# A change to a kernel

A Trainium2 kernel in Tile. Each change is traced through the code before it is run; then its result is given, and at the end why.

## The inputs

From the reference program:

~~~python
D_MODEL = 1024
BATCH = 1
SEQ = 512
DEPTH = 2
N_A = DEPTH // 2
N_B = DEPTH - N_A
N_VRES = max(N_A - 1, 0)
HEAD_DIM = 64
N_HEADS = D_MODEL // HEAD_DIM
D_FF = 4 * D_MODEL
DECAY_LORA = 64
AAA_LORA = 64
MV_LORA = 32
GATE_LORA = 160
Q_BLOCK = 128
N_MOD = 6
NORM_EPS = 1e-6
GN_EPS = 64e-5
L2_EPS = 1e-12
DEPTH_2 = 1
DN_HEADS = 8
DN_HEAD_DIM = 128
DN_WIDTH = DN_HEADS * DN_HEAD_DIM
CONV_K = 5
CHUNK = 64
MLA_HEADS = 8
Q_LORA = 512
KV_LORA = 256
NOPE_DIM = 128
ROPE_DIM = 64
V_DIM = 128
QK_DIM = NOPE_DIM + ROPE_DIM
MLA_WIDTH = MLA_HEADS * V_DIM
ROPE_THETA = 10000.0
N_EXPERTS = 16
CAPACITY_FACTOR = 2
D_EXPERT = 1024
N_BRANCHES = 2
EPS = 1e-6
IN_SPLITS = (3 * DN_WIDTH,
             DN_WIDTH,
             2 * DN_HEADS,
             2 * DN_HEADS,
             Q_LORA,
             KV_LORA,
             ROPE_DIM,
             N_BRANCHES * D_MODEL)
N_IN = sum(IN_SPLITS)
_drawn_inputs = setup_inputs
def setup_inputs(seed=0):
    out = dict(first_inputs(seed))
    for name, value in second_inputs(seed + 1).items():
        if name != "x":
            out[name + "_2"] = value
    return out
def setup_inputs(seed=0):
    import zlib
    import numpy as np
    out = dict(_drawn_inputs(seed))
    spreads = {}
    factors = {'rw_w1': 8.0,
     'rw_w2': 8.0,
     'rw_kk': 5.01,
     'rw_ka': 4.448,
     'rw_lnw': 4.926,
     'rw_lnb': 8.0,
     'kv_norm_g': 8.0,
     'kv_mod_b': 8.0,
     'kv_kg': 8.0,
     'fx_qg': 8.0,
     'final_g': 2.766,
     'b_mod_2': 3.941,
     'g_mix_2': 5.59,
     'a_log_2': 2.767,
     'dn_o_gain_2': 7.481,
     'q_gain_2': 8.0,
     'w_uq_2': 4.487,
     'kv_gain_2': 8.0,
     'g_ffn_2': 4.936}
    for name, (base, spread) in spreads.items():
        noise = np.random.default_rng([zlib.crc32(name.encode()), seed]).standard_normal(out[name].shape)
        drawn = base * np.exp(spread * noise) if base else spread * noise
        out[name] = __import__('jax').numpy.asarray(drawn.astype(out[name].dtype))
    for name, factor in factors.items():
        out[name] = (out[name] * factor).astype(out[name].dtype)
    return out
~~~

## The kernel

This version passes the check below. Parts that the changes do not touch are left out, as marked.

~~~python
import contextlib
import itertools
import numpy as _np
import concourse.bass as bass
import concourse.bacc as _bacc
import concourse.tile as _tile
from concourse import mybir
from concourse.bass_utils import run_bass_kernel_spmd as _run
F32 = mybir.dt.float32
F32R = mybir.dt.float32r
I32 = mybir.dt.int32
AF = mybir.ActivationFunctionType
OP = mybir.AluOpType
AX = mybir.AxisListType
PSUM = bass.MemoryType.PSUM
DRAM = bass.MemoryType.DRAM
D = 1024
T = 512
KT = 8
NF = 23
NS = 24
NG = 12
PL = 2
# ... lines 24 to 34 stand in the diff
def _consts():
    c = {}
    i = _np.arange(128)
    c["ident"] = _np.eye(128)
    c["ones"] = _np.ones((128, 128))
    s, t = (i % 64)[:, None], _np.arange(64)[None, :]
    c["gmask"] = _np.concatenate([s < t, s <= t], 1)
    s1 = _np.tile((_np.arange(512) % 64 != 0)[None], (128, 1))
    for nh in (1, 2):
        hs, sl = _np.zeros((128, 2, 32)), _np.zeros((128, 8, nh))
        for hd in range(nh):
            for a in range(2):
                for b in (0, 16):
                    hs[hd * 64:hd * 64 + 128 // nh, a, nh * a + hd + b] = 1
                    for j in range(4):
                        sl[32 * j + nh * a + hd + b, 4 * a + j, hd] = 1
        c[f"hsum{nh}"], c[f"hsel{nh}"] = hs.reshape(128, 64), sl.reshape(128, 8 * nh)
    c["part"] = _np.stack([i % 32 >= 16, _np.where(i % 32 < 16, 1, -1)], 1)
    s2 = _np.concatenate([_np.zeros((128, 384)), _np.where(i[None, :] <= i[:, None], 0.0, -1e30)], 1)
    c["bo2"] = i[:, None] // 64 == _np.arange(2)[None]
    c["modsel"] = (i[:, None] % 32 == i[None, :] % 32) * 1.0
    c["le"] = i[:, None] <= i[None, :]
    c["lt"] = i[:, None] < i[None, :]
    c["ge"] = i[:, None] >= i[None, :]
    c["gt"] = i[:, None] > i[None, :]
    c["qscale"] = _np.where(i[:, None] % 16 == 0, 128.0 ** -0.5, 1.0)
    c["invf"] = (10000.0 ** (-(i % 32) / 32.0))[:, None]
    rot = _np.zeros((128, 128))
    for m in range(128):
        rot[m + 32 if m % 64 < 32 else m - 32, m] = -1.0 if m % 64 < 32 else 1.0
    c["rot"] = rot
    c["iota64"] = _np.tile(_np.arange(1, 65)[None], (128, 1))
    vals = [1e-6, 64e-5, 4e-6, 1e-12]
    c["eps"] = _np.tile(_np.array(vals)[None], (128, 1))
    out, off, o = [], {}, 0
    for k in _LASTING + [k for k in c if k not in _LASTING]:
        v = c[k].astype(_np.float32)
        out.append(v)
        off[k] = (o, v.shape[1])
        o += v.shape[1]
    masks = _np.stack([s1, s2]).astype(_np.float32)
    return _np.ascontiguousarray(_np.concatenate(out, 1)), off, masks
_LASTING = ["ident", "ones", "modsel", "iota64", "eps"]
_COLS = [
    ("c", 8), ("c_2", 8), ("mod_b", 96), ("norm_mix_g", 16), ("norm_mlp_g", 16),
# ... lines 80 to 99 left out
class K:
    def __init__(self, tc, nc, A, coff, poff):
        self.tc, self.nc, self.A = tc, nc, A
# ... lines 103 to 106 left out
        self.loads = []
# ... lines 108 to 111 left out
    def s(self, dt=F32, shape=None):
        if self.fs:
            return self.fp.tile([128, 512], dt, name=self.nm("f"), tag="f")
        return self.sp.tile([128, 512] if shape is None else shape, dt, name=self.nm("s"), tag="s")
    def psr(self):
        return self.bank("b")
    def ps(self):
        return self.bank("f" if self.fb else "b")
# ... lines 120 to 136 left out
    def wsplit(self, src, shape, lo_eng=None):
# ... lines 138 to 141 left out
        for sl, ap in src:
            self.loads.append(nc.sync.dma_start(raw[:, :, sl], ap).ins)
# ... lines 144 to 163 left out
    def dense_fm(self, W, h, n0, n1, use, kt0=0):
        self.dense_cols(W, h, [[(c, min(128, n1 - c))] for c in range(n0, n1, 128)], use, kt0)
    def dense_cols(self, W, h, tiles, use, kt0=0, pre=(), first=0):
# ... lines 167 to 170 left out
        for n, (m0, m1) in enumerate(zip(m0s, m0s[1:])):
            grp = tiles[m0:m1]
            runs, ms, o = [], [], 0
            for t in grp:
                ms.append((o, sum(w for _, w in t)))
# ... lines 176 to 181 left out
            late = m0 and self.hold
# ... lines 183 to 193 left out
            pts = [self.ps() for _ in ms]
# ... lines 195 to 200 left out
            for i, pt in enumerate(pts):
                use(m0 + i, pt)
    def dense_tm(self, W, h, n0, n1, use):
        self.dense_tmc(W, h, [[(c, 512)] for c in range(n0, n1, 512)], use)
    def dense_tmc(self, W, h, blocks, use):
# ... lines 206 to 208 left out
        for cb, runs in enumerate(blocks):
            pts = [self.ps() for _ in range(4)]
            ks = self.wel // 512
            for k0 in range(0, nk, ks):
                src, o = [], 0
                kn = min(ks, nk - k0)
                for c, cw in runs:
                    src.append((slice(o, o + cw), W[k0 * 128:(k0 + kn) * 128, c:c + cw].rearrange("(k p) n -> p k n", p=128)))
                    o += cw
                hi, lo = self.wsplit(src, [128, kn, w])
                for k in range(kn):
                    for tt in range(4):
                        a, b = h[k0 + k]
                        at, bt = a[:, tt * 128:tt * 128 + 128], b[:, tt * 128:tt * 128 + 128]
                        nc.tensor.matmul(pts[tt][:, :w], at, hi[:, k], start=(k0 + k == 0), stop=False)
                        nc.tensor.matmul(pts[tt][:, :w], at, lo[:, k], start=False, stop=False)
                        nc.tensor.matmul(pts[tt][:, :w], bt, hi[:, k], start=False, stop=(k0 + k == nk - 1))
            for tt in range(4):
                use(cb, tt, pts[tt])
    def headsum(self, pss, sqs, a, nh):
        for j, sq in enumerate(sqs):
            self.nc.tensor.matmul(pss[32 * j:32 * j + 32], self.cst(f"hsum{nh}")[:, a * 32:a * 32 + 32], sq,
                                  start=(a == 0), stop=(a == 1), skip_group_check=True)
# ... lines 232 to 250 left out
    def mod_setup(self):
        nc = self.nc
        self.crep = {}
        for n in ("c", "c_2"):
            ca = self.mp.tile([128, 8], F32, name=self.nm("ca"))
            nc.scalar.activation(ca, self.col(n, 0, 8), AF.Silu)
# ... lines 257 to 259 left out
    def mod_gen(self, jobs):
        nc = self.nc
        steps = [(job, hb, kh, j) for job in jobs for hb in range(2) for kh in range(2) for j in (0, 2)]
        def load(i):
            (_, W, v, _, _), hb, kh, j = steps[i]
            raw = self.mq.tile([128, 2, 512], F32, name=self.nm("mr"), tag="mr", bufs=4)
            r0, c0 = kh * 512 + j * 128, v * 1024 + hb * 512
            nc.sync.dma_start(raw, W[r0:r0 + 256, c0:c0 + 512].rearrange("(k p) n -> p k n", p=128))
            return raw
        held = [load(i) for i in range(3)]
        for i, ((cn, W, v, bias, out), hb, kh, j) in enumerate(steps):
            if i + 3 < len(steps):
                held.append(load(i + 3))
# ... lines 273 to 277 left out
            for d in range(2):
                q = slice(32 * (j + d), 32 * (j + d) + 32)
                nc.tensor.matmul(pt[q], self.crep[cn][:, kh * 4 + j + d, :], raw[:, d],
                                 start=(kh == 0), stop=(kh == 1), skip_group_check=True)
# ... lines 282 to 290 left out
    def mod_vgen(self, jobs):
        nc = self.nc
        steps = [(job, hb, k) for job in jobs for hb in range(2) for k in range(0, 8, 2)]
        def load(i):
            (_, W, v, _, _), hb, k = steps[i]
            raw = self.mq.tile([128, 2, 512], F32, name=self.nm("mr"), tag="mr", bufs=4)
            c0 = v * 1024 + hb * 512
            nc.sync.dma_start(raw, W[k * 128:k * 128 + 256, c0:c0 + 512].rearrange("(k p) n -> p k n", p=128))
            return raw
        held = [load(i) for i in range(3)]
        for i, ((cn, W, v, bias, out), hb, k) in enumerate(steps):
            if i + 3 < len(steps):
                held.append(load(i + 3))
# ... lines 304 to 306 left out
            for d in range(2):
                c = self.crep[cn][:, k + d, 0:1]
# ... lines 309 to 312 left out
            if hb and k == 6:
                pt = self.bank("m")
                a3 = acc.rearrange("p h (m i) -> p (h m) i", i=128)
                for j in range(4):
                    q = slice(32 * j, 32 * j + 32)
                    nc.tensor.matmul(pt[q, 0:256], self.cst("ones")[:, 0:32], a3[:, :, q], start=True, stop=True,
                                     skip_group_check=True)
# ... lines 320 to 330 left out
    def sumsq(self, xT, w=None):
        nc = self.nc
        accs, terms = [], []
        for k, x in enumerate(xT):
            sq = self.s()
            if k == len(xT) - PL and w is None:
                self.norm_table()
            if w is None:
# ... lines 339 to 374 left out
    def norm_mod(self, xT, rstd, G, sh, new=None):
        nc = self.nc
        out, ts, hs = [], [], []
        for k in range(len(xT) + 2):
            if k < len(xT):
                t = self.s()
                nc.vector.scalar_tensor_tensor(t, xT[k], G[:, k:k + 1], rstd, op0=OP.mult, op1=OP.mult)
# ... lines 382 to 402 left out
    def mod_pgen(self, job):
        nc = self.nc
        cn, W, v, bias, out = job
        held = []
        for i in range(8):
            r0, c0 = i % 4 * 256, v * 1024 + i // 4 * 512
            raw = self.s(), self.s()
            for d in range(2):
                nc.sync.dma_start(raw[d], W[r0 + d * 128:r0 + d * 128 + 128, c0:c0 + 512])
# ... lines 412 to 414 left out
        for i in range(8):
            raw, pt = held.pop(0), pts[i // 4]
            for d in range(2):
                g = 2 * (i % 2) + d
                nc.tensor.matmul(pt[32 * g:32 * g + 32], self.crep[cn][:, 2 * (i % 4) + d, :], raw[d], start=(i % 4 < 2),
                                 stop=(i % 4 > 1), skip_group_check=True)
            yield
        po = self.ps()
        for i, pt in enumerate(pts):
            tp = self.s()
            nc.vector.transpose(tp, pt)
            nc.tensor.matmul(po[:, i * 16:i * 16 + 16], self.cst("modsel"), tp[:, 0:512:32], start=(i == 0), stop=(i == 1),
                             skip_group_check=True)
# ... lines 428 to 431 left out
    def rwkv(self, x_dram, G, sh, gt, xT):
        nc, tc, A = self.nc, self.tc, self.A
# ... lines 434 to 437 left out
        for k in range(KT):
            t = self.s()
            nc.vector.scalar_tensor_tensor(t, xT[k], G[:, k:k + 1], rstd, op0=OP.mult, op1=OP.mult)
# ... lines 441 to 457 left out
        for k in range(KT):
            xw, xa = mix(1, k), mix(4, k)
            nc.tensor.matmul(pwa[0:64], wa[:, k, 0:64], xw, start=(k == 0), stop=(k == 7), skip_group_check=True)
            nc.tensor.matmul(pwa[64:128], wa[:, k, 64:128], xa, start=(k == 0), stop=(k == 7), skip_group_check=True)
# ... lines 462 to 501 left out
        V = [[None, None] for _ in range(4)]
# ... lines 503 to 536 left out
        AR = [[None, None] for _ in range(8)]
        BK = [[None, None] for _ in range(8)]
        pbon = self.ps()
        held = []
# ... lines 541 to 545 left out
        def sum_bonus(p, prod):
            for tt in range(4):
                nc.tensor.matmul(pbon[:, tt * 16 + 2 * p:tt * 16 + 2 * p + 2], prod[:, tt * 128:tt * 128 + 128],
                                 self.cst("bo2"), start=(p == 0 and tt == 0), stop=(p == 7 and tt == 3),
                                 skip_group_check=True)
        def make_r(p, pt):
# ... lines 552 to 556 left out
            W = self.wp.tile([128, 8, 65], F32, name=self.nm("W"), tag="w65")
# ... lines 558 to 595 left out
        with tc.tile_pool(name="rwb", bufs=2, side="right", reuse_waits="tile") as bp:
# ... lines 597 to 604 left out
            def prepare(hf):
# ... lines 606 to 609 left out
                for p in range(8):
# ... lines 611 to 614 left out
                    for ci in range(4):
                        cs = slice(ci * 128, ci * 128 + 128)
                        for hd in range(2):
                            q = slice(hd * 64, hd * 64 + 64)
                            nc.tensor.matmul(pts[hd][:, cs], bk[q, cs], ar[q, cs], start=(ci == 0), stop=(ci == 3),
                                             skip_group_check=True)
# ... lines 621 to 682 left out
                for ub in range(0, 32, 16):
                    pt = self.ps()
                    for u in range(16):
                        for q0, q1 in qs:
                            nc.tensor.matmul(pt[q1, u * 32:u * 32 + 32], GBh[q0, ub + u, 32:64], TT[q0, ub + u],
                                             start=(u == 0), stop=(u == 15), skip_group_check=True)
# ... lines 689 to 691 left out
                    for u in range(16):
                        for q0, q1 in qs:
                            nc.tensor.matmul(pt[q0, u * 32:u * 32 + 32], W1[q1, ub + u], GBh[q1, ub + u, 32:64],
                                             start=(u == 0), stop=(u == 15), skip_group_check=True)
# ... lines 696 to 714 left out
            GH = []
# ... lines 716 to 751 left out
            step = lambda n, m: [next(z, None) for z in [gt8] * n + [bn8] * m]
            pr1 = prepare(1)
            with self.behind(100000, slots=False):
                next(pr1)
# ... lines 756 to 761 left out
            for c in range(8):
                hf, ci = c // 4, c % 4
                if c == 4:
                    with tc.issue_after(self.last_pe()), self.behind(0, slots=False):
# ... lines 766 to 775 left out
                for g in range(2):
                    zy[g] = self.ps()
                    for hh in range(8):
                        for o, cx in ((0, ca), (64, cr)):
                            nc.tensor.matmul(zy[g][o:o + 64, hs[hh]], X[hf][8 * g + hh][:, cx], sv[g][:, hs[hh]],
                                             start=(hh == 0), stop=(hh == 7 and o == 0), skip_group_check=True)
# ... lines 782 to 791 left out
                for hh in range(8):
                    for g in range(2):
                        nc.tensor.matmul(pu[g][0:64, hs[hh]], GB[hf][gq[g], hh * 4 + ci, 0:64], z[g][gq[g], hs[hh]],
                                         start=(hh == 0), stop=(hh == 7), skip_group_check=True)
# ... lines 796 to 799 left out
                if c < 7:
                    pn = self.ps()
                    for hh in range(8):
                        o = ci * 128 + (hh % 2) * 64
                        for g in range(2):
                            nc.tensor.matmul(pn[gq[g], hs[hh]], BKt[hf][(8 * g + hh) // 2][:, o:o + 64], sv[g][:, hs[hh]],
                                             start=(hh == 0), stop=(hh == 7), skip_group_check=True)
# ... lines 807 to 809 left out
                for hh in range(8):
                    for g in range(2):
                        nc.tensor.matmul(zy[g][64:128, hs[hh]], GB[hf][gq[g], hh * 4 + ci, 64:128], us[g][gq[g], hs[hh]],
                                         start=False, stop=(hh == 7), skip_group_check=True)
# ... lines 814 to 820 left out
                if c > 3:
                    with tc.issue_after(mid), self.behind(150, slots=False):
# ... lines 823 to 837 left out
        for p in range(8):
# ... lines 839 to 842 left out
            G, H = GH[p]
            nc.vector.scalar_tensor_tensor(G, pa, self.col("rw_lnw", p), G, op0=OP.mult, op1=OP.mult)
            nc.vector.tensor_tensor(G, G, H, op=OP.add)
            z.append(self.split(G, lo_eng=nc.gpsimd if p % 4 else nc.vector))
# ... lines 847 to 854 left out
        next(self.rest)
        self.dense_cols(A["rw_wo"], z, [[(c, 128)] for c in range(0, D, 128)], use_o, pre=pre, first=1)
        return xo
    def mlp(self, xT, G, sh, gt, up, down, sp, fill, pre=(), prime=None):
# ... lines 859 to 862 left out
        h = self.norm_mod(xT, rstd, G, sh)
# ... lines 864 to 887 left out
        held = [score(u) for u in units[:ahead]]
# ... lines 889 to 893 left out
    def fox(self, xT, Gkv, shkv, G, sh, gt):
        nc, tc, A = self.nc, self.tc, self.A
# ... lines 896 to 906 left out
        if FI[1]:
            with self.behind(50, slots=False):
                next(self.rest)
# ... lines 910 to 944 left out
        on = self.s()
# ... lines 946 to 955 left out
        V = [[None, None] for _ in range(4)]
# ... lines 957 to 960 left out
        h = self.norm_mod(xT, rstd, G, sh)
# ... lines 962 to 978 left out
        def gate(p):
            with self.behind(50, slots=False):
# ... lines 981 to 1028 left out
        def finish(u, L):
# ... lines 1030 to 1045 left out
            for sb in range(qt + 1):
                nc.tensor.matmul(po[p][q, qt * 128:N], V[sb][hh // 8][:, vs], t[:, sb * 128:sb * 128 + 128],
                                 start=(sb == 0 and qt == 0), stop=(sb == qt), skip_group_check=True)
# ... lines 1049 to 1058 left out
        if FI[2]:
            next(self.rest)
# ... lines 1061 to 1083 left out
    def behind(self, by=1000000, slots=True):
# ... lines 1085 to 1087 left out
        self.fs, self.fb = slots, True
# ... lines 1089 to 1091 left out
    def run(self, gen):
        for _ in gen:
            pass
    def dense_gen(self, chunks, ps, los):
# ... lines 1096 to 1109 left out
        for i, (W, kt0, nk, tiles, h, use, tm) in enumerate(chunks):
            hi, lo = nxt
            h = h() if callable(h) else h
            if tm:
                wd = sum(w for _, w in tiles[0])
                outs = [(hi, lo, [(a[:, tt * 128:tt * 128 + 128], b[:, tt * 128:tt * 128 + 128]) for a, b in h], tt, 128, wd) for tt in range(4)]
            else:
                outs, o = [], 0
                for j, t in enumerate(tiles):
                    w = sum(w for _, w in t)
# ... lines 1120 to 1133 left out
    def fm_chunks(self, W, cols, h, use, nk=8, kt0=0, per=1):
# ... lines 1135 to 1138 left out
    def dn_gates(self, pt):
        nc, A = self.nc, self.A
# ... lines 1141 to 1143 left out
        T = lambda n: self.mp.tile([128, 4, 16], F32, name=n, bufs=1)
        B, Gm, w, e, l, sm = (T(n) for n in ("gB", "gG", "gw", "ge", "gl", "gs"))
# ... lines 1146 to 1152 left out
        nc.scalar.activation(B, v[:, :, 0:16], AF.Tanh, scale=0.5)
        nc.vector.tensor_tensor(Gm, v[:, :, 16:32], rep[:, 1:2].to_broadcast([128, 4, 16]), op=OP.add)
        nc.vector.tensor_scalar(B, B, 0.5, 0.5, op0=OP.mult, op1=OP.add)
# ... lines 1156 to 1169 left out
        for a, b in (("le", "ge"), ("gt", "lt"), ("ones", "ones")):
            pt = self.ps()
            for d, mk in enumerate((a, b)):
                nc.tensor.matmul(pt[:, 0:64].rearrange("p (t h) -> p t h", h=16)[:, :, d * 8:d * 8 + 8], self.cst(mk),
                                 Gm[:, :, d * 8:d * 8 + 8], start=(d == 0), stop=True, skip_group_check=True)
# ... lines 1175 to 1180 left out
        nc.vector.tensor_scalar(nB, B, -1.0, None, op0=OP.mult)
        nc.vector.tensor_tensor(BL, B, EL, op=OP.mult)
        return dict(B=B, G=Gm, EG=EG, ET=ET, nEG=nEG, nB=nB, BL=BL)
    def tri_inverse2(self, bp, UB):
# ... lines 1185 to 1216 left out
        for u in range(16):
            for x, y, o in xy:
                nc.tensor.matmul(pt[Q[y], u * 32:u * 32 + 32], UB[Q[x], o + u, Q[y]], T1[Q[x], o + u],
                                 start=(u == 0), stop=(u == 15), skip_group_check=True)
# ... lines 1221 to 1223 left out
        for u in range(16):
            for x, y, o in xy:
                nc.tensor.matmul(pt[Q[x], u * 32:u * 32 + 32], W1[Q[y], u], UB[Q[y], o + u, Q[y]],
                                 start=(u == 0), stop=(u == 15), skip_group_check=True)
# ... lines 1228 to 1234 left out
        H = [slice(0, 64), slice(64, 128)]
# ... lines 1236 to 1240 left out
        for ub in (0, 8):
            pt = self.ps()
            for u in range(8):
                for x, y, o in xy:
                    nc.tensor.matmul(pt[x, u * 64:u * 64 + 64], UB[x, o + ub + u, x], idn[x, x],
                                     start=(u == 0), stop=(u == 7), skip_group_check=True)
            nc.scalar.activation(T2[:, ub:ub + 8], pair(pt), AF.Copy)
        yield 0.7
        for ub in (0, 8):
            pt = self.ps()
            for u in range(8):
                for x, y, o in xy:
                    nc.tensor.matmul(pt[y, u * 64:u * 64 + 64], UB[x, o + ub + u, y], T2[x, ub + u],
                                     start=(u == 0), stop=(u == 7), skip_group_check=True)
            nc.vector.tensor_copy(W2[:, ub:ub + 8], pair(pt))
        yield 0.7
        for ub in (0, 8):
            pt = self.ps()
            for u in range(8):
                for x, y, o in xy:
                    nc.tensor.matmul(pt[x, u * 64:u * 64 + 64], W2[y, ub + u], UB[y, o + ub + u, y],
                                     start=(u == 0), stop=(u == 7), skip_group_check=True)
# ... lines 1263 to 1282 left out
    def dn_group(self, bp, tiles, gi, gs, Zs, out):
# ... lines 1284 to 1320 left out
        for i in range(4):
# ... lines 1322 to 1327 left out
            for d in range(2):
# ... lines 1329 to 1331 left out
                for c, cs in enumerate(csl):
                    nc.scalar.activation(bm[:, cs], self.cst(incl), AF.Copy, scale=gs["G"][:, c, dh:dh + 1])
                pe = self.ps()
                for cs in csl:
                    nc.tensor.matmul(pe[:, cs], self.cst(A), bm[:, cs], start=(cs.start == 0), stop=True, skip_group_check=True)
# ... lines 1337 to 1342 left out
            for cs in csl:
                nc.tensor.matmul(pk[:, cs], kT[i][:, cs], kT[i][:, cs], start=(cs.start == 0), stop=True, skip_group_check=True)
                nc.tensor.matmul(pq[:, cs], kT[i][:, cs], qT[i][:, cs], start=(cs.start == 0), stop=True, skip_group_check=True)
# ... lines 1346 to 1361 left out
        for st in range(4):
            cc = (st, 3 - st)
            Z, pz = [None, None], [None, None]
            if st > 0:
                pk, pq = [self.ps(), self.ps()], [None, None]
                for d in range(2):
                    for i in range(4):
                        nc.tensor.matmul(pk[d][:, hsl[i]], kT[i][:, csl[cc[d]]], S[d][:, hsl[i]], start=(i == 0), stop=True, skip_group_check=True)
# ... lines 1370 to 1372 left out
                for d in range(2):
                    c = cc[d]
                    pq = self.ps()
                    for i in range(4):
                        nc.tensor.matmul(pq[:, hsl[i]], qT[i][:, csl[c]], S[d][:, hsl[i]], start=(i == 0), stop=True, skip_group_check=True)
                    if O[c] is None:
# ... lines 1379 to 1386 left out
            for d in range(2):
                c = cc[d]
                pz = self.ps()
                for i in range(4):
                    nc.tensor.matmul(pz[:, hsl[i]], UB[:, d * 16 + i * 4 + c, :], V[i][:, csl[c]] if st == 0 else Z[d][:, hsl[i]],
                                     start=(i == 0), stop=True, skip_group_check=True)
# ... lines 1393 to 1396 left out
                for i in range(4):
                    nc.scalar.activation(VN[d][:, hsl[i]], pz[:, hsl[i]], AF.Copy, scale=col(gs["B"], c, d, i))
            yield 1.5
            if st < 3:
                for d in range(2):
                    c = cc[d]
                    pn = self.ps()
                    for i in range(4):
                        nc.tensor.matmul(pn[:, hsl[i]], KTk[i][:, csl[c]], VS[d][:, hsl[i]], start=(i == 0), stop=True, skip_group_check=True)
# ... lines 1406 to 1412 left out
            for d in range(2):
                c = cc[d]
                po = self.ps()
                for i in range(4):
                    nc.tensor.matmul(po[:, hsl[i]], IN[d][i][:, csl[c]], VN[d][:, hsl[i]], start=(i == 0), stop=True, skip_group_check=True)
                if O[c] is None:
# ... lines 1419 to 1446 left out
    def mixer(self, H, bpm):
        nc, tc, A = self.nc, self.tc, self.A
# ... lines 1449 to 1453 left out
        W = A["w_in_2"]
# ... lines 1455 to 1498 left out
        with self.behind(2000000, slots=False):
# ... lines 1500 to 1503 left out
            for _ in range(62):
                next(gen)
# ... lines 1506 to 1517 left out
        self.open_slots(SL)
# ... lines 1519 to 1544 left out
    def rope(self, x, cs, sn, rows=128):
        nc = self.nc
        q = slice(0, rows)
        pr = self.ps()
        nc.tensor.matmul(pr[q], self.cst("rot")[q, q], x[q], start=True, stop=True)
        t = self.s()
        nc.vector.tensor_tensor(t[q], pr[q], sn[q], op=OP.mult)
        nc.gpsimd.tensor_tensor(x[q], x[q], cs[q], op=OP.mult)
        nc.gpsimd.tensor_tensor(x[q], x[q], t[q], op=OP.add)
    def mla_gen(self, cks, H, out):
        nc, A = self.nc, self.A
# ... lines 1556 to 1583 left out
        Qd, Kt, V = [None] * 12, [], [[None] * 4 for _ in range(2)]
# ... lines 1585 to 1614 left out
        W, wu, wk = A["w_in_2"], A["w_uq_2"], A["w_ukv_2"]
# ... lines 1616 to 1627 left out
        def load(h):
            if h < 8:
                if h % 2 == 0:
                    QR[h // 2] = self.fetch(Qd[8 + h // 2])
                r = QR[h // 2]
                a = self.s(F32R)
                q = [slice(0, 64), slice(64, 128)][::1 - 2 * (h % 2)]
                nc.scalar.activation(a[q[0]], r[q[0]], AF.Copy)
                nc.gpsimd.tensor_tensor(a[q[1]], r[q[0]], a[q[0]].bitcast(F32), op=OP.subtract)
                QK[h] = self.split(self.fetch(Qd[h]), lo_eng=nc.gpsimd) + (a, q[0]) + self.split(Kt[h], lo_eng=nc.vector)
                Kt[h] = None
        def score(u):
            h, qt = u
            if h == 0 and qt == 0:
                load(0)
            if qt == 0:
                load(h + 1)
# ... lines 1645 to 1664 left out
        def finish(u, L):
# ... lines 1666 to 1679 left out
            for sb in range(4):
                nc.tensor.matmul(po[0][:, dq], V[h // 4][sb][:, o:o + 128], t[:, sb * 128:sb * 128 + 128],
                                 start=(sb == 0 and qt == 0), stop=(sb == 3), skip_group_check=True)
# ... lines 1683 to 1690 left out
        held = [score(u) for u in units[:3]]
# ... lines 1692 to 1698 left out
    def route(self, xT, G, sh, meanwhile):
        nc, A = self.nc, self.A
# ... lines 1701 to 1707 left out
        with self.behind(0, slots=False):
# ... lines 1709 to 1712 left out
            nc.vector.tensor_tensor(wg[:, :, 0:16], wr, bc(G), op=OP.mult)
# ... lines 1714 to 1719 left out
        for k in range(KT):
# ... lines 1721 to 1725 left out
            nc.tensor.matmul(p4[j:j + 32], wg[:, k], xT[k], start=(k < 4), stop=False, skip_group_check=True)
            nc.tensor.matmul(p4[j:j + 32], w1, sq, start=False, stop=(k > 3), skip_group_check=True)
# ... lines 1728 to 1730 left out
        for tt in range(4):
            nc.tensor.matmul(pl[:, tt * 32:tt * 32 + 32], l4[:, tt * 128:tt * 128 + 128], self.cst("modsel")[:, 0:32],
                             start=(tt == 0), stop=(tt == 3), skip_group_check=True)
# ... lines 1734 to 1763 left out
        for t, a in zip((sel, cnt), pos):
# ... lines 1765 to 1767 left out
            v = pp[:, 0:64].rearrange("p (t e) -> p t e", e=16)
            if t is sel:
                nc.scalar.activation(a, v, AF.Copy)
            else:
                nc.vector.tensor_tensor(a, v, pos[0], op=OP.mult)
        return aff, pos[1]
    def experts(self, ring, xT, gain, sh, gt):
        nc, tc, A = self.nc, self.tc, self.A
        idn = self.cst("ident")
        ht = []
        def token_major(rs):
            for tt in range(4):
                row = []
                for b in range(2):
                    pt = self.ps()
                    for j in range(4):
                        nc.tensor.transpose(pt[:, j * 128:j * 128 + 128], xT[4 * b + j][:, tt * 128:tt * 128 + 128], idn)
                    t, hi, lo = self.s(), self.s(F32R), self.s(F32R)
                    nc.scalar.activation(t, pt, AF.Copy, scale=rs[:, tt:tt + 1])
                    nc.scalar.activation(hi, t, AF.Copy)
                    nc.gpsimd.tensor_tensor(lo, t, hi.bitcast(F32), op=OP.subtract)
                    row.append((hi, lo))
                ht.append(row)
        aff, pos = self.route(xT, gain, sh, token_major)
        iot = self.cst("iota64")
        XE, OH = [[None] * 4 for _ in range(4)], [[None] * 2 for _ in range(4)]
        OT = [None] * 8
        def hots(hp):
            for tt in range(4):
                if tt % 2 == 0:
                    OH[hp][tt // 2] = self.s(F32R)
                o = (tt % 2) * 256
                nc.vector.tensor_tensor(OH[hp][tt // 2][:, o:o + 256].rearrange("p (e s) -> p e s", s=64),
                                        pos[:, tt, 4 * hp:4 * hp + 4].unsqueeze(2).to_broadcast([128, 4, 64]),
                                        iot.unsqueeze(1).to_broadcast([128, 4, 64]), op=OP.is_equal)
        def gather(hp, f):
            pt = self.ps()[:, 0:256]
            fs = slice((f % 4) * 128, (f % 4) * 128 + 128)
            for tt in range(4):
                hi, lo = ht[tt][f // 4]
                oh = OH[hp][tt // 2][:, (tt % 2) * 256:(tt % 2) * 256 + 256]
                nc.tensor.matmul(pt, hi[:, fs], oh, start=(tt == 0), stop=False)
                nc.tensor.matmul(pt, lo[:, fs], oh, start=False, stop=(tt == 3))
            if f % 2 == 0:
                XE[hp][f // 2] = self.s()
# ... lines 1813 to 1824 stand in the diff
            nc.vector.tensor_tensor(h.rearrange("p (t e s) -> p t e s", e=2, s=64),
                                    pos[:, :, 2 * pr:2 * pr + 2].unsqueeze(3).to_broadcast([128, 4, 2, 64]),
                                    iot.unsqueeze(1).unsqueeze(1).to_broadcast([128, 4, 2, 64]), op=OP.is_equal)
            pt, pg = self.ps(), self.ps()
            for tt in range(4):
                nc.tensor.transpose(pt[:, tt * 128:tt * 128 + 128], h4[:, tt], idn)
            for tt in range(4):
                nc.tensor.matmul(pg[:, 0:16], h4[:, tt], aff[:, tt], start=(tt == 0), stop=(tt == 3))
            OT[pr] = self.s(F32R)
            nc.scalar.activation(OT[pr], pt, AF.Copy)
            for e in range(2):
                q = slice(64 * e, 64 * e + 64)
                nc.vector.tensor_copy(gate[q, pr:pr + 1], pg[q, 2 * pr + e:2 * pr + e + 1])
        def rest():
            for fs, hps in ((range(8), (1,)), (range(4), (2, 3)), (range(4, 8), (2, 3))):
                for hp in hps:
                    if fs[0] == 0:
                        hots(hp)
                    for f in fs:
                        gather(hp, f)
                        yield
                    if fs[-1] == 7:
                        OH[hp] = None
            del ht[:]
        pieces = rest()
        hots(0)
        for f in range(GA):
# ... lines 1852 to 1881 stand in the diff
                t = self.s()
                nc.scalar.activation(t, pt, AF.Copy)
                HT.append(t)
            def down(pt, w, k):
                for i in range(len(w[0])):
                    for e in range(2):
                        q = slice(64 * e, 64 * e + 64)
                        o = ((k + i) % 4) * 128 + 64 * e
                        n = w[e][i].shape[-1]
                        last = nc.tensor.matmul(pt[q, :n], HT[(k + i) // 4][:, o:o + 64], w[e][i], start=(k + i == 0), stop=(k + i == 7),
                                                skip_group_check=True)
                return last
            def add(py, ms):
                n = 128 * len(ms)
                hi, lo = self.s(F32R), self.s(F32R)
                nc.scalar.activation(hi[:, :n], py[:, :n], AF.Copy, scale=gate[:, pr:pr + 1])
                nc.vector.scalar_tensor_tensor(lo[:, :n], py[:, :n], gate[:, pr:pr + 1], hi[:, :n].bitcast(F32), op0=OP.mult, op1=OP.subtract)
                for j, m in enumerate(ms):
                    js = slice(j * 128, j * 128 + 128)
                    pt = self.ps()
                    nc.tensor.matmul(pt, hi[:, js], OT[pr], start=True, stop=False)
                    nc.tensor.matmul(pt, lo[:, js], OT[pr], start=False, stop=True)
                    nc.vector.scalar_tensor_tensor(xT[m], pt, gt[:, m:m + 1], xT[m], op0=OP.mult, op1=OP.add)
            def square(m, add_to=None):
                sq = self.s()
                nc.scalar.activation(sq, xT[m], AF.Square)
                if add_to is not None:
                    nc.vector.tensor_tensor(sq, sq, add_to, op=OP.add)
                return sq
            if pr % 2:
                XE[hp] = None
            W = A["w_down_2"]
# ... lines 1914 to 1920 stand in the diff
                    next(pieces, None)
                for n in range(2):
                    add(Yp[n], range(4 * n, 4 * n + 4))
            else:
                self.ln_exp()
                pss = self.ps()
                sq = left = None
                for m0, m1 in zip(CUT, CUT[1:]):
# ... lines 1929 to 1939 stand in the diff
                            for m in left[1]:
                                sq = square(m, sq)
                            left = None
                    left = py, range(m0, m1)
                for m in range(m0 - 1, 8):
                    with tc.issue_after(last.ins):
                        nc.tensor.matmul(pss, self.cst("ones"), sq, start=(m < m0), stop=(m == 7))
                    if m < m0:
                        add(*left)
                    if m < 7:
                        sq = square(m + 1)
        return pss
    def begin(self, st, slots=66):
        tc, nc = self.tc, self.nc
        self.cp = st.enter_context(tc.tile_pool(name="cp", bufs=1))
        self.mpm = tc.tile_pool(name="mp", bufs=1)
        self.mp = self.mpm.__enter__()
        n0, n1 = sum(self.coff[n][1] for n in _LASTING), sum(w for _, w in self.coff.values())
        self.C = self.cp.tile([128, n0], F32, name="C")
        self.C2 = self.mp.tile([128, n1 - n0], F32, name="C2")
        nc.scalar.dma_start(self.C, self.A["C"][:, :n0])
        nc.scalar.dma_start(self.C2, self.A["C"][:, n0:])
        nP = sum(n for _, n in _COLS) + len(_HEADS)
        self.P = self.mp.tile([128, nP], F32, name="P")
        nc.scalar.dma_start(self.P, self.A["P"])
        self.dp = st.enter_context(tc.tile_pool(name="dp", bufs=1, space=DRAM))
        self.open_psum(b=5, f=2, m=1)
        self.open_mq()
        self.open_slots(slots)
    def open_mq(self):
        self.mqm = self.tc.tile_pool(name=self.nm("mq"), bufs=1, side="right", reuse_waits="tile")
        self.mq = self.mqm.__enter__()
    def open_psum(self, **bufs):
        self.pb = bufs
        self.ppm = self.tc.tile_pool(name=self.nm("pp"), bufs=1, space=PSUM, reuse_waits="tile")
        self.pp = self.ppm.__enter__()
    def close_psum(self):
        self.ppm.__exit__(None, None, None)
    def bank(self, tag):
        return self.pp.tile([128, 512], F32, name=self.nm("ps" + tag), tag=tag, bufs=self.pb[tag])
    def open_slots(self, slots):
        self.scm = self.tc.tile_pool(name=self.nm("sp"), bufs=slots, reuse_waits="tile")
        self.sp = self.scm.__enter__()
    def close_slots(self):
        self.scm.__exit__(None, None, None)
# ... lines 1985 to 1992 left out
    def mods(self, cn, W, b, vs, M):
        return [(cn, W, v, self.col(b[0], b[1] + v * 8, 8), M[:, v]) for v in vs]
    def last_pe(self):
        return next(i for i in reversed(self.nc.cur_bb.bb.instructions) if i.engine == mybir.EngineType.PE)
    def spare(self, n):
        traced = self.nc.cur_bb.bb.instructions
        eng = mybir.EngineType.PE if self.done < 32 else mybir.EngineType.DVE
        last = next(i for i in reversed(traced) if i.engine == eng)
        m = min(n, self.ahead)
        self.ahead -= m
        with self.behind(50, slots=False), self.tc.issue_after(last):
            for _ in range(n - m):
                self.done += 1
                next(self.rest, None)
    def fill(self, n):
        self.ahead += n - 1
        with self.tc.issue_after(self.last_pe()):
            for _ in range(n):
                next(self.rest)
# ... lines 2012 to 2014 left out
    def program(self, out):
        tc, nc, A, col = self.tc, self.nc, self.A, self.col
        with contextlib.ExitStack() as st:
# ... lines 2018 to 2022 left out
            m0, m1, m2 = ("mod_b", 0), ("mod_b", 48), ("b_mod_2", 0)
            xT = self.load_x(A["xT"])
            self.run(self.mod_gen(self.mods("c", A["mod_w"][0], m0, (1, 0), M0)))
            G = self.gain(col("norm_mix_g", 0, 8), M0[:, 1])
            early = self.mods("c", A["mod_w"][0], m0, (2, 4, 3, 5), M0)
            late = (self.mods("c", A["kv_mod_w"], ("kv_mod_b", 0), (1, 0), MK)
                    + self.mods("c", A["mod_w"][1], m1, (1, 0, 2, 4, 3, 5), M1))
# ... lines 2030 to 2034 left out
            xT = self.rwkv(A["xT"], G, M0[:, 0], lambda: self.affine(M0[:, 2], 1.0, 1.0), xT)
            self.need(4)
            G = self.gain(col("norm_mlp_g", 0, 8), M0[:, 4])
            def ahead():
                self.pre = [self.wsplit_slots(A["kv_w"])]
                if FI[1]:
                    next(self.rest)
            xT = self.mlp(xT, G, M0[:, 3], self.affine(M0[:, 5], 1.0, 1.0), A["mlp_up"][0], A["mlp_down"][0], SM[0], FI[0], prime=ahead)
            self.need(12)
            Gk = self.gain(col("kv_norm_g", 0, 8), MK[:, 1])
            G = self.gain(col("norm_mix_g", 8, 8), M1[:, 1])
            xT = self.fox(xT, Gk, MK[:, 0], G, M1[:, 0], self.affine(M1[:, 2], 1.0, 1.0))
            G = self.gain(col("norm_mlp_g", 8, 8), M1[:, 4])
            xT = self.mlp(xT, G, M1[:, 3], self.affine(M1[:, 5], 1.0, 1.0), A["mlp_up"][1], A["mlp_down"][1], SM[1], FI[2], self.pre)
# ... lines 2049 to 2057 left out
            G = self.gain(col("g_mix_2", 0, 8), M2[:, 1])
            nc.vector.tensor_tensor(G, G, col("final_g", 0, 8), op=OP.mult)
            r1, r2 = self.rstd_twice(xT, col("final_g", 0, 8))
            new = lambda: self.fp.tile([128, 512], F32R, name=self.nm("f"), tag="f")
            h = self.norm_mod(xT, r2, G, M2[:, 0], new)
# ... lines 2063 to 2067 left out
            H = [h]
            del h
            Gf = self.gain(col("g_ffn_2", 0, 8), M2[:, 4])
            gl = self.cp.tile([128, 8], F32, name="gl")
            nc.vector.tensor_copy(gl, col("g_final_2", 0, 8))
            mh = self.mixer(H, bpm)
            xT = self.load_x(xd)
            gt = self.affine(M2[:, 2], 0.5, 0.0)
            def use_o(m, pt):
                nc.vector.scalar_tensor_tensor(xT[m], pt, gt[:, m:m + 1], xT[m], op0=OP.mult, op1=OP.add)
            self.dense_fm(A["w_out_2"], mh, 0, D, use_o)
            del mh
            self.close_weights()
            fpm.__exit__(None, None, None)
            rms = [tc.tile_pool(name=f"ring{i}", bufs=n, side="right", reuse_waits="tile") for i, n in enumerate((RR - RE, RE)) if n]
            rgs = [m.__enter__() for m in rms]
            pools = itertools.cycle([rgs[-1]] * RE + [rgs[0]] * (RR - RE))
            ring = lambda: next(pools).tile([128, 2, 1024], F32, name=self.nm("rg"), tag="rg")
            rstd = self.rstd_of(self.experts(ring, xT, Gf, M2[:, 3], M2[:, 5]))
            for k in range(KT):
                nc.vector.scalar_tensor_tensor(xT[k], xT[k], gl[:, k:k + 1], rstd, op0=OP.mult, op1=OP.mult)
                nc.sync.dma_start(out[k * 128:k * 128 + 128], xT[k])
            for m in rms[::-1]:
                m.__exit__(None, None, None)
            self.close_slots()
            self.mpm.__exit__(None, None, None)
            self.close_psum()
    def load_x(self, ap):
        out = []
        for k in range(KT):
            x = self.s()
            self.nc.sync.dma_start(x, ap[k * 128:k * 128 + 128])
            out.append(x)
        return out
_DEV = [
    ("mod_w", "mod_w", None), ("kv_mod_w", "kv_mod_w", None), ("mlp_up", "mlp_up", None), ("mlp_down", "mlp_down", None),
    ("kv_w", "kv_w", None), ("pos", "positions_2", None),
    ("a_log_2", "a_log_2", "row"), ("dt_bias_2", "dt_bias_2", "row"),
] + [(n, n, 0) for n in (
    "rw_wr", "rw_wk", "rw_wv", "rw_wo", "rw_w1", "rw_w2", "rw_a1", "rw_a2", "rw_g1", "rw_g2", "fx_wqg", "fx_wo", "w_mod_2",
    "w_in_2", "w_uq_2", "w_ukv_2", "w_o_dn_2", "w_o_mla_2", "w_out_2", "w_router_2", "w_gate_2", "w_up_2", "w_down_2")]
def kernel(**inputs):
    arrays = {}
    C, coff, arrays["masks"] = _consts()
    P, poff = _pcols(inputs)
    arrays["C"], arrays["P"] = C, P
    arrays["xT"] = _np.ascontiguousarray(_np.asarray(inputs["x"])[0].T)
# ... lines 2115 to 2121 stand in the diff
        A[n] = nc.dram_tensor(nm, a.shape, mybir.dt.from_np(a.dtype), kind="ExternalInput").ap()
        feed[nm] = a
    out = nc.dram_tensor("out_0_dram", (D, T), F32, kind="ExternalOutput").ap()
    with _tile.TileContext(nc) as tc:
        K(tc, nc, A, coff, poff).program(out)
    nc.finalize()
    r = _run(nc, [feed], core_ids=[0])
    return _np.ascontiguousarray(r.results[0]["out_0_dram"].T)[None]
~~~

## The check

Each version is built for the chip and then run in the instruction-level simulator with its race detector on. The run must end, and the outputs must be finite and agree with the reference within bounds. A version can fail by a data race, a semaphore race, a deadlock, NaN or inf, wrong values, a read of memory that it has not written, or a refusal by the build. The simulator fills memory that was never written with NaN and refuses most reads of bytes that still belong to an earlier tile. Tile gives a tile its slot at its first write; tiles of one tag take their slots in the order in which the code first writes them, while other ready work may be reordered; a deadlock over slots is found when the kernel is built.

## Change 1, to the kernel above

~~~diff
--- before.py
+++ after.py
@@ -24,11 +24,10 @@
 FI = (1, 1, 0)
 CUT = (0, 4, 6, 8)
 LE = (0, 3, 4, 5)
-RR = 16
-RE = 5
-RO = 1
+RR = 17
+RE = 9
 SL = 38
-GA = 2
+GA = 4
 GA_ = (0, 0, 0, 0, 2, 2, 1, 0)
 GB_ = (0, 0, 0, 0, 2, 2, 2, 2)
 SM = (1, 1)
@@ -1813,12 +1812,12 @@
             nc.scalar.activation(XE[hp][f // 2][:, (f % 2) * 256:(f % 2) * 256 + 256], pt, AF.Identity,
                                  scale=gain[:, f:f + 1], bias=sh[:, f:f + 1])
         gate = self.mp.tile([128, 8], F32, name="gate", bufs=1)
-        def load(W, e, k0):
-            w = ring()
+        def load(W, e, k0, kn, c0, cn):
+            w = ring().rearrange("p a n -> p (a n)")[:, :kn * cn].rearrange("p (k n) -> p k n", n=cn)
             with tc.issue_after(between.pop(0)) if between else contextlib.nullcontext():
-                nc.sync.dma_start(w, W[e, k0 * 128:k0 * 128 + 256].rearrange("(k p) n -> p k n", p=128))
+                nc.sync.dma_start(w, W[e, k0 * 128:(k0 + kn) * 128, c0:c0 + cn].rearrange("(k p) n -> p k n", p=128))
             return w
-        between = self.loads[-8:][RO:][:RE]
+        between = self.loads[-14:][:RE]
         def slots(pr):
             h = self.s()
             h4 = h.rearrange("p (t c) -> p t c", c=128)
@@ -1852,30 +1851,29 @@
             gather(0, f)
         for pr in range(8):
             hp = pr // 2
-            G = [self.ps() for _ in range(2)]
-            U = [self.ps() for _ in range(2)]
-            for W, B in ((A["w_gate_2"], G), (A["w_up_2"], U)):
-                for k0 in range(0, 8, 2):
-                    w = [load(W, 2 * pr + e, k0) for e in range(2)]
-                    for k in range(2):
-                        for n in range(2):
+            HT = []
+            for n in range(2):
+                G, U = self.ps(), self.ps()
+                for W, B in ((A["w_gate_2"], G), (A["w_up_2"], U)):
+                    for k0 in (0, 4):
+                        w = [load(W, 2 * pr + e, k0, 4, n * 512, 512) for e in range(2)]
+                        for k in range(k0, k0 + 4):
                             for e in range(2):
                                 q = slice(64 * e, 64 * e + 64)
-                                o = k * 256 + (pr % 2) * 128 + 64 * e
-                                nc.tensor.matmul(B[n][q], XE[hp][k0 // 2][:, o:o + 64], w[e][:, k, n * 512:n * 512 + 512],
-                                                 start=(k0 + k == 0), stop=(k0 + k == 7), skip_group_check=True)
-                    if pr == 0 and B is G and k0 + GA < 8:
-                        for f in (k0 + GA, k0 + GA + 1):
-                            gather(0, f)
-                    if B is U and k0 == 6:
-                        slots(pr)
-                    elif pr or B is U:
-                        next(pieces, None)
-            HT = []
-            for n in range(2):
+                                o = (k % 2) * 256 + (pr % 2) * 128 + 64 * e
+                                nc.tensor.matmul(B[q], XE[hp][k // 2][:, o:o + 64], w[e][:, k - k0],
+                                                 start=(k == 0), stop=(k == 7), skip_group_check=True)
+                        if pr == 0 and n == 0 and B is G:
+                            if k0 == 0:
+                                for f in range(GA, 8):
+                                    gather(0, f)
+                        elif n and B is U and k0:
+                            slots(pr)
+                        else:
+                            next(pieces, None)
                 sg = self.s()
-                nc.scalar.activation(sg, G[n], AF.Silu)
-                nc.vector.tensor_tensor(sg, U[n], sg, op=OP.mult)
+                nc.scalar.activation(sg, G, AF.Silu)
+                nc.vector.tensor_tensor(sg, U, sg, op=OP.mult)
                 pt = self.ps()
                 for j in range(4):
                     nc.tensor.transpose(pt[:, j * 128:j * 128 + 128], sg[:, j * 128:j * 128 + 128], idn)
@@ -1914,7 +1912,7 @@
             if pr < 7:
                 Yp = [self.ps() for _ in range(2)]
                 for k0 in range(0, 8, 2):
-                    w = [load(W, 2 * pr + e, k0) for e in range(2)]
+                    w = [load(W, 2 * pr + e, k0, 2, 0, 1024) for e in range(2)]
                     for k in range(2):
                         for n in range(2):
                             down(Yp[n], [[x[:, k, n * 512:n * 512 + 512]] for x in w], k0 + k)
@@ -1929,11 +1927,8 @@
                     py, n = self.ps(), 128 * (m1 - m0)
                     kn = min(8, 2048 // n)
                     for k0 in range(0, 8, kn):
-                        w = []
-                        for e in range(2):
-                            t = ring().rearrange("p a n -> p (a n)")[:, :kn * n].rearrange("p (k n) -> p k n", n=n)
-                            nc.sync.dma_start(t, W[2 * pr + e, k0 * 128:(k0 + kn) * 128, m0 * 128:m1 * 128].rearrange("(k p) n -> p k n", p=128))
-                            w.append([t[:, k] for k in range(kn)])
+                        w = [load(W, 2 * pr + e, k0, kn, m0 * 128, n) for e in range(2)]
+                        w = [[t[:, k] for k in range(kn)] for t in w]
                         last = down(py, w, k0)
                         if left:
                             add(*left)
@@ -2115,7 +2110,7 @@
     for name, src, i in _DEV:
         a = _np.asarray(inputs[src])
         arrays[name] = _np.ascontiguousarray(a.reshape(1, -1) if i == "row" else a if i is None else a[i])
-    nc = _bacc.Bacc("TRN2", target_bir_lowering=False, num_devices=1)
+    nc = _bacc.Bacc("TRN2", target_bir_lowering=False, num_devices=1, dynamic_dma_scratch_size=1024)
     A, feed = {}, {}
     for n, a in arrays.items():
         nm = f"in_{n}_dram"
~~~

### Trace

1. The diff, in order.
- Constants: RR 16 to 17, RE 5 to 9, RO removed, GA 2 to 4. SL stays 38.
- `load`: takes kn, c0, cn and reshapes the ring tile. `between` becomes 9 entries of `self.loads`.
- Gate/up loop: one column half n at a time, with one bank each for G and U, and k0 in (0, 4). Gathers, `slots` and `next(pieces)` move. `HT` is created before the n loop.
- Down loads go through the new `load`, in both branches.
- `Bacc` gets `dynamic_dma_scratch_size=1024`.

2. Ring space. A ring tile is 2*1024*4 = 8192 bytes per partition, so the rings grow from 131072 to 139264 bytes. The Trainium skill's SBUF page gives 224 KiB active, with 16 KiB normally kept as DMA descriptor scratch. If the new argument is in bytes per partition, it frees 15360 bytes against 8192 more used. The printed loads use sync and scalar queues, which use no software descriptor ring. The pool split is ring0 = 8 and ring1 = 9, and `cycle` gives nine then eight, so each pool's count is met.

3. Do the new views fit? Gate/up: kn*cn = 4*512 = 2048, the whole tile. Down: 2*1024 = 2048. Last pair: n = 512 gives kn 4, and n = 256 gives kn 8, both 2048. The rhs `w[e][:, k - k0]` is [128, 512] with index 0..3, and the source columns n*512..n*512+512 lie inside 1024. Fits.

4. Does `between` make a cycle? The edges run from weight loads traced earlier to expert loads traced later, on the same sync queue. Every edge points forward in trace order, and the pops stop when the list is empty. No cycle comes from these edges alone.

5. Is XE[0] written before it is read? GA = 4 gathers f = 0..3, filling XE[0][0] and XE[0][1]. At pr = 0, n = 0, G, k0 = 0, k runs 0..3 and reads exactly those. Then f = 4..7 are gathered, and k0 = 4 reads XE[0][2] and XE[0][3]. The offset (k%2)*256 matches the gather's (f%2)*256.

6. Accumulation flags. Each half q of G is started at k = 0 and stopped at k = 7. The halves are partitions 0-63 and 64-127, so they are different quadrants; the skill's PSUM page says a start clears only the quadrants written in its bank. G and U have separate banks. HT gets two entries, and `HT[(k + i) // 4]` indexes 0 and 1.

7. Piece counts. `rest` yields 24 pieces: #1-8 for hp 1, #9-12 for hp 2 f 0-3, #13-16 for hp 3 f 0-3, then eight more. New pr = 0 pulls 2 (U, n = 0) + 2 (G, n = 1) + 1 (U, n = 1) + 4 (down) = 9. Pr = 1 pulls 7 + 4, ending at 20. XE[1] is ready before pr = 2, and all 24 are done within pr = 2, before pr = 4. Values are in time.

8. How many `s` slots does this timing need? Pool `sp` was opened with SL = 38. Lines 1519 to 1544 are left out, so another opening cannot be excluded by sight. The passing rings took 128 of 208 KiB, leaving 80 KiB = 40 slots before the C tile (452*4 = 1808 bytes), `mp` and `gl`. C alone makes 40 impossible, so the count is at most 39.

9. The old order at pr = 1, piece #13. Old pr = 0 pulled 3 + 4 = 7, so in pr = 1 G pulled #8-11 and U pulled #12 (k0 = 0), #13 (k0 = 2), #14 (k0 = 4). By #13, XE[0][0] and XE[0][1] had had their last reader, as U covers both halves n at each k0. Live: xT 8, `ht` 4*2*2 = 16, XE[0] 2, XE[1] 4, OH[2] 2, XE[2] 2, OH[3] 2, XE[3] 1 = 37. This fits 38. Its later peak at #15, with the HT tiles, reaches 39, but HT[0] is freed by down matmuls that need no later slot, so the wait ends.

10. The new order at pr = 1. n = 0 G pulls #10, #11; n = 0 U pulls #12 after k0 = 0 and #13 after k0 = 4. All of XE[0] is still to be read by n = 1, for G and then U. At #13, `hots(3)` takes 2 and f = 0 takes XE[3][0]. Live: xT 8, `ht` 16 (its b = 0 half is read by #13-16, its b = 1 half by the last eight pieces), XE[0] 4, XE[1] 4, OH[2] 2, XE[2] 2, OH[3] 2, XE[3] 1 = 39. HT, `sg` and OT[0] of pr = 0 are not counted, as their readers are earlier. With 38 slots, XE[3][0] has none.

11. Can any of the 38 be freed without it? XE[0][0] is the first candidate: its last readers are the n = 1 U matmuls. Tag order puts `sg` of n = 0 after XE[3][0], so `sg` is not written. The transposes into n = 0's `pt` need `sg`. That `pt` comes before n = 1's G and U in the bank tag's order, so those banks cannot be first written. Hence the n = 1 matmuls never start and XE[0] stays held.

12. The others: `ht` and OH[2] are held for the final eight gathers, whose XE tiles come later. OH[3] waits for those too. XE[1] is read in pr = 2 and 3, XE[2] in pr = 4, and xT in each `add`, whose hi and lo are later `s` tiles. Each release lies behind the blocked tile.

13. With 39 slots instead, XE[3][0] fits, but n = 0's `sg` is the 40th. It needs XE[0] freed by n = 1, and n = 1's banks stand behind the transpose of `sg`. The same cycle forms, so the left-out opening does not rescue it within the bound of step 8.

14. Weighing. The views, indices, flags and first reads close. The scratch argument is a smaller uncertainty about space. The strongest finding is the slot cycle at pr = 1: splitting by n keeps XE[0] alive through #13 while the pieces run ahead. It rests on the tag order, not on timing, so the build should find it on every schedule. The forecast is a deadlock over slots.

Verdict before the run: it deadlocks (chance of passing: 12 in 100).

### Result

The version deadlocked.

~~~text
DeadlockException: Deadlock detected!
Tile s3922_19916 (needed by I-19917, InstActivation from kernel.py::1812) is waiting for a slot of tag 's' of pool 'sp3728' (bufs=38); all of that tag's slots are held by s3729_18918, s3730_18920, s3731_18922, s3732_18924, s3733_18926, s3734_18928, s3735_18930, s3736_18932, s3787_19279, s3788_19280, s3791_19290, s3792_19291, s3795_19301, s3796_19302, s3799_19312, s3800_19313, s3803_19323, s3804_19324, s3807_19334, s3808_19335, s3811_19345, s3812_19346, s3815_19356, s3816_19357, s3824_19412, s3827_19433, s3834_19468, s3837_19489, s3846_19540, s3858_19597, s3865_19642, s3883_19727, s3889_19763,  [cut]
Tile rg3978_20171 (needed by I-20172, InstDMACopy from kernel.py::1818) is waiting for a slot of tag 'rg' of pool 'ring0' (bufs=8); all of that tag's slots are held by rg3928_19930, rg3929_19932, rg3954_20062, rg3956_20082, rg3957_20084, rg3960_20105, rg3961_20107, rg3977_20169.
Tile rg3982_20194 (needed by I-20195, InstDMACopy from kernel.py::1818) is waiting for a slot of tag 'rg' of pool 'ring1' (bufs=9); all of that tag's slots are held by rg3931_19952, rg3932_19954, rg3935_19975, rg3936_19977, rg3938_19997, rg3939_19999, rg3949_20037, rg3950_20039, rg3953_20060.
If the tiles on a line above must be live at the same time, raise bufs= for their tag or give some of them another tag.
  line 2120, in kernel: with _tile.TileContext(nc) as tc:
~~~

## Trying a fix

Step 10 found it: `s3922_19916`, written at line 1812, is XE[3][0] of piece #13, pulled in pr = 1 while XE[0] (3824, 3827, 3834, 3837) holds four of the 38 slots. The visible holder list is cut. The pulls must wait until XE[0] has been read.

~~~diff
--- before.py
+++ after.py
@@ -1870,5 +1870,5 @@
                         elif n and B is U and k0:
                             slots(pr)
-                        else:
+                        elif pr != 1:
                             next(pieces, None)
                 sg = self.s()
~~~

Down at pr = 1 now pulls #10 to #13, after XE[0]. The count is then 35, and OT[1], hi and lo in `add` make exactly 38. At pr = 2, #15 reaches 36, #16 frees half of `ht`, and all 24 pieces end before pr = 4. Code order therefore fits. The tight 38 and the smaller DMA scratch remain risks; the unchanged values and indices weigh for a pass. Chance of passing: 84 in 100.

The patched version passed the check.

The run confirms that the patched version builds and passes; it was not run on a chip. The patch cures the fault and keeps the rest of the change. Its code no longer interleaves gathers with the gate and up matmuls of `pr == 1`. "The pulls must wait until XE[0] has been read" is too broad: #10 to #12 fit before it, #12 at 36 live tiles.

## Why change 1 failed

The rule that decides is the check's own: tiles of one tag are first written in the order in which the code writes them, so no later tile of `s` can pass a blocked one. Before the change `for n in range(2):` stood inside the k loop. Both column halves read an XE[0] tile at the same k0, so its first two tiles were free before XE[3] opened.

On a chip. The build stops while the instructions are being ordered, so no program exists and nothing reaches a chip.

The trace in hindsight. The forecast was right, by the real cause. Steps 10 and 11 decided it and hold.

Step 12 is wrong for half of `ht`: the final eight gathers read only its b = 1 tiles. The b = 0 tiles have their last reader in piece 16, as step 10 implies. They stay held all the same, because the banks of pieces 14 to 16 come after the transpose bank of n = 0's `sg` in tag order, so the conclusion stands.

Step 8 rested on left-out lines for the pool's count; `bufs=38` settles it. Step 2 left the scratch argument's unit open. The patched version passed with that argument and both ring counts kept, so the space suffices, but no message states the unit. The 39-slot case of step 13 was not run.

To carry over. When a loop over output columns is moved outside the contraction loop, recount the shared tag at each interleaved allocation: the input tiles now live until the last column pass, and a new tile first written in an earlier pass may need their slots.
